# A change to a kernel

A Trainium2 kernel in raw Bass. Each change is traced through the code before it is run; then its result is given, and at the end why.

## The inputs

From the reference program:

~~~python
D_MODEL = 1024
BATCH = 1
SEQ = 1024
DEPTH = 1
DEC_BATCH = 8
DEC_SEQ = 4
PAST_LEN = 2048
PAGE_SIZE = 128
ATT_WIDTH = D_MODEL // 2
CONV_WIDTH = D_MODEL - ATT_WIDTH
DIFF_HEAD_DIM = 64
ATT_V_DIM = 2 * DIFF_HEAD_DIM
N_ATT_HEADS = ATT_WIDTH // ATT_V_DIM
IN_COLS = 3 * ATT_WIDTH + 2 * CONV_WIDTH
CONV_K = 31
N_BUCKETS = 32
MAX_DISTANCE = 128
N_MEM = 256
N_X_HEADS = 4
X_HEAD_DIM = D_MODEL // N_X_HEADS
D_FF = ((8 * D_MODEL + 3 * 256 - 1) // (3 * 256)) * 256
Q_BLOCK = 128
RMS_EPS = 1e-6
LN_EPS = 1e-5
ATT_SCALE = DIFF_HEAD_DIM ** -0.5
X_SCALE = X_HEAD_DIM ** -0.5
kernel_name = "hymba_diffattn_conformer_step"
~~~

The reference program's inputs, by name, type and shape:

~~~text
x_prompt: float32 [1, 1024, 1024]
x_sample: float32 [8, 4, 1024]
mem_prompt: float32 [1, 256, 1024]
cache_k: float32 [1, 160, 128, 4, 128]
cache_v: float32 [1, 160, 128, 4, 128]
state_conv: float32 [1, 8, 30, 512]
cache_mem_k: float32 [1, 8, 256, 4, 256]
cache_mem_v: float32 [1, 8, 256, 4, 256]
page_table: int32 [8, 16]
rel_bias_table: float32 [32, 4]
norm_mix_pre: float32 [1, 1024]
norm_mix_post: float32 [1, 1024]
w_in: float32 [1, 1024, 2560]
lambda_q1: float32 [1, 64]
lambda_k1: float32 [1, 64]
lambda_q2: float32 [1, 64]
lambda_k2: float32 [1, 64]
subln_g: float32 [1, 128]
dw_w: float32 [1, 31, 512]
dw_b: float32 [1, 512]
conv_ln_g: float32 [1, 512]
conv_ln_b: float32 [1, 512]
beta_att: float32 [1, 512]
beta_conv: float32 [1, 512]
w_out: float32 [1, 1024, 1024]
norm_x_pre: float32 [1, 1024]
norm_x_post: float32 [1, 1024]
w_xq: float32 [1, 1024, 1024]
w_xk: float32 [1, 1024, 1024]
w_xv: float32 [1, 1024, 1024]
w_xo: float32 [1, 1024, 1024]
norm_ffn_pre: float32 [1, 1024]
norm_ffn_post: float32 [1, 1024]
w_gate: float32 [1, 1024, 2816]
w_up: float32 [1, 1024, 2816]
w_down: float32 [1, 2816, 1024]
~~~

## The kernel

This version passes the check below. Parts that the changes do not touch are left out, as marked.

~~~python
import math
from contextlib import ExitStack
import numpy as np
import concourse.bass as bass
from concourse import mybir
F32 = mybir.dt.float32
F32R = mybir.dt.float32r
I32 = mybir.dt.int32
ALU = mybir.AluOpType
ACT = mybir.ActivationFunctionType
AX = mybir.AxisListType
ds = bass.ds
P = 128
D = 1024
TP = 1024
DB, DS = 8, 4
TS = DB * DS
T = TP + TS
KT = D // P
CHUNK = T // 3
NH = 4
CT = 4
CK = 31
PAGES = 16
NBUCKET = 32
NMEM = 256
DFF = 2816
QT = TP // P
ROWS = 8
SC = DB * NH * ROWS
SCALE = 64 ** -0.5
XSCALE = 256 ** -0.5
LAM_INIT = 0.8 - 0.6 * math.exp(0.0)
RMS_EPS, LN_EPS = 1e-6, 1e-5
MASKED = -1e30
GROUPS = [8, 8, 6]
PHASES = [("in", 10), ("out", 4), ("mem", 8), ("xq", 4), ("xo", 4),
# ... lines 38 to 44 left out
ALL_TILES = 2 * _n
VROW = {"mix_pre": 0, "mix_post": 8, "x_pre": 16, "x_post": 24, "ffn_pre": 32, "ffn_post": 40,
        "subln": 48, "dw_b": 49, "ln_g": 53, "ln_b": 57, "b_att": 61, "b_conv": 65}
NVEC = 69
# ... lines 49 to 67 left out
def hymba_step(nc, io):
    ctx = ExitStack()
    with ctx:
        def sem(name):
            return ctx.enter_context(nc.semaphore(name))
        base = (nc.sbuf_base + 31) // 32 * 32
        XB = KT * T * 4
        R1, R2A, R2B, R3 = base, base + 2 * XB, base + 3 * XB, base + 4 * XB
        RW = R3 + XB
        RC = RW + 32768
        TB4 = T * 4
        def at(name, shape, dt, off):
            return nc.alloc_sbuf_tensor_at(name, shape, dt, offset=off)
        XH = at("XH", [P, KT, T], F32R, R1)
        XL = at("XL", [P, KT, T], F32R, R1 + XB)
        H = at("H", [P, KT, T], F32, R2A)
        QK = at("QK", [P, KT, T], F32, R2A)
        Y = at("Y", [P, KT, T], F32, R3)
        HH = at("HH", [P, 8, T], F32R, R2A)
        HL = at("HL", [P, 8, T], F32R, R2B)
        RAW = [at(f"RAW{i}", [P, 8, 256], F32, RW + 8192 * i) for i in range(2)]
        WH = [at(f"WH{i}", [P, 8, P], F32R, RW + 16384 + 4096 * i) for i in range(2)]
        WL = [at(f"WL{i}", [P, 8, P], F32R, RW + 24576 + 4096 * i) for i in range(2)]
        IDENT = at("IDENT", [P, P], F32, RC)
        ONES = at("ONES", [P, P], F32, RC + 512)
        VECS = at("VECS", [P, 72], F32, RC + 1024)
        DW = at("DW", [P, 128], F32, RC + 1312)
        SMALL = at("SMALL", [P, 128], F32, RC + 1824)
        BIAST = at("BIAST", [P, NH, 256], F32, RC + 2336)
        TA = at("TA", [P, T], F32, RC + 2336)
        TB = at("TB", [P, T], F32, RC + 2336 + TB4)
        SB15 = at("SB15", [P, NH, 2, DS], F32, RC + 6432)
        NB = at("NB", [TS, DS, NH], F32, RC + 6560)
        KTOK = at("KTOK", [P, QT, P], F32, RC + 6656)
        SNEW = at("SNEW", [TS, SC], F32, RC + 6656)
        B4 = at("B4", [P, 4, NH * ROWS], F32, RC + 6656 + 1024)
        PM = at("PM", [P, SC], F32, RC + 6656 + 2048)
        QBS = at("QBS", [P, NH * (32 + ROWS)], F32, RC + 6656 + 3072)
        SNR = at("SNR", [P, 2, TS], F32, RC + 6656 + 3712)
        VROWS = at("VROWS", [NVEC, P], F32, R1)
        DWROWS = at("DWROWS", [CK * CT, P], F32, R1 + 512)
        LROWS = at("LROWS", [1, 4, 64], F32, R1 + 1024)
        TAB = at("TAB", [NBUCKET + 1, NH], F32, R1 + 2048)
        HOT = at("HOT", [NBUCKET + 1, 1024], F32, R1 + 2304)
        BVEC = at("BVEC", [NH, 384], F32, R1 + 6400)
        STATE = at("STATE", [120, 2, 512], F32, R1 + 8192)
        XIN = [at(f"XIN{i}", [P, D], F32, R3 + 4096 * i) for i in range(4)]
        XSIN = at("XSIN", [TS, D], F32, R3 + 16384)
        GP = at("GP", [P, CT, CK - 1 + TP], F32, R2B)
        GS = at("GS", [P, CT, DB, CK - 1 + DS], F32, R2B + 16864)
        ST = [at(f"ST{i}", [P, T], F32, R2B + 21216 + TB4 * i) for i in range(2)]
        KNEW = at("KNEW", [TS, 512], F32, R2B + 21216 + 2 * TB4)
        VNEW = at("VNEW", [TS, 512], F32, R2B + 21216 + 2 * TB4 + 2048)
        VTOK = at("VTOK", [P, QT, 512], F32, R3)
        CY = at("CY", [P, CT, T], F32, R3 + 16384)
        PT = at("PT", [P, P], I32, R2B + 21216 + 2 * TB4)[64:65, :]
        OTHER = at("OTHER", [TS, DB], F32, RC + 1824 + 352)
        VS = at("VS", [P, NH, TS], F32, R3 + 33280)
        OSB = at("OSB", [P, P], F32, R3 + 33280)
        PG = at("PG", [P, PAGES, 512], F32, R1)
        SD = at("SD", [P, 2, PAGES * P], F32, R1 + 32768)
        CNEW = at("CNEW", [P, CT, TS], F32, R1 + 36864)
        CTOK = at("CTOK", [TS, 2, 512], F32, R1 + 32768)
        KTS = [at(f"KTS{i}", [P, 512], F32, R1 + 49152 + 2048 * i) for i in range(2)]
        VST = [at(f"VST{i}", [P, 8, 32], F32, R1 + 49152 + 1024 * i) for i in range(2)]
        OB = at("OB", [P, 512], F32, R1 + 51200)
        PB = [at("PB0", [P, 2, TP], F32, R1 + 53248), at("PB1", [P, 2, TP], F32, R2B + 21216)]
        WT = at("WT", [P, QT, P], F32, R1 + 61440)
        QZ = at("QZ", [P, 2, P], F32, R1 + 65536)
        QB = at("QB", [P, DB, NH, ROWS], F32, R1 + 66560)
        def norm_scratch(tag, off, off2):
            t = [at(f"{tag}{i}", [P, T], F32, off + TB4 * i) for i in range(4)]
            u = [at(f"{tag}t{i}", [P, T], F32, off2 + TB4 * i) for i in range(2)]
            return t + u
        N0 = [None] + [at(f"N0{i}", [P, T], F32, R3 + 20480 + TB4 * i) for i in range(3)] \
            + [at(f"N0t{i}", [P, T], F32, R2B + 21216 + TB4 * i) for i in range(2)]
        NM = norm_scratch("NM", R2B + 16384, RC + 2336)
        MG = [at(f"MG{i}", [P, T], F32, R2B + 21216 + TB4 * i) for i in range(2)] \
            + [at(f"MGt{i}", [P, T], F32, RC + 2336 + TB4 * i) for i in range(2)]
        SEL = at("SEL", [P, NH, P], F32, R3)
        MRAW = at("MRAW", [P, 2, D], F32, R2B + 8192)
        KMT = at("KMT", [P, KT, NMEM], F32, R2B)
        VM = at("VM", [P, 2, D], F32, R2B + 8192)
        MH = at("MH", [P, KT, NMEM], F32R, R1)
        ML = at("ML", [P, KT, NMEM], F32R, R1 + 8192)
        VMT = at("VMT", [P, KT, NMEM], F32, R1 + 16384)
        KMTOK = at("KMTOK", [P, 2, D], F32, R1 + 24576)
        CKV = [at(f"CKV{i}", [P, 2, D], F32, R1 + 8192 * i) for i in range(2)]
        Q2S = [at(f"Q2S{i}", [P, KT, P], F32, R1 + 16384 + 4096 * i) for i in range(2)]
        XP = [at(f"XP{i}", [P, NH, NMEM], F32, R1 + 24576 + 4096 * i) for i in range(2)]
        XPT = [at(f"XPT{i}", [P, 8, P], F32, R1 + 32768 + 4096 * i) for i in range(2)]
        CKT = [at(f"CKT{i}", [P, 2, NMEM], F32, R1 + 40960 + 2048 * i) for i in range(2)]
        XS = at("XS", [P, NMEM], F32, R1 + 45056)
        OX = at("OX", [P, NMEM], F32, R1 + 46080)
        YZ = at("YZ", [P, KT, DB * (TS + DS)], F32, R1 + 49152)
        PTZ = at("PTZ", [P, 2, NH, DB * (TS + DS)], F32, R1 + 58368)
        HST = [at(f"HST{i}", [P, KT, P], F32, R1 + 4096 * i) for i in range(2)]
        OUTS = [at(f"OUTS{i}", [P, D], F32, R1 + 8192 + 4096 * i) for i in range(2)]
        PS = ctx.enter_context(nc.psum_tensor("PS", [P, 8, 512], F32))
        PSF = PS[:, :, :].rearrange("p b n -> p (b n)")
        hD = nc.dram_tensor("h_spill", (P, KT * T), F32, kind="Internal").ap()
        bD = nc.dram_tensor("bias_rows", (NH, P, 384), F32, kind="Internal").ap()
        EPS, LEPS = SMALL[:, 0:1], SMALL[:, 1:2]
        NLAM = SMALL[:, 2:3]
        LAMW = SMALL[0:1, 4:12]
        GATT = SMALL[:, 12:16]
# ... lines 174 to 177 left out
        RAT = [SMALL[:, 36 + i:37 + i] for i in range(2)]
        DMX, DMXN = SMALL[:, 40:42], SMALL[:, 42:44]
        DNM, DSUM, DSUMN, DRS = (SMALL[:, 80 + 2 * i:82 + 2 * i] for i in range(4))
        XMX = [SMALL[:, 44 + 4 * i:48 + 4 * i] for i in range(2)]
        XNM = [SMALL[:, 52 + 4 * i:56 + 4 * i] for i in range(2)]
        XSUM = [SMALL[:, 60 + 4 * i:64 + 4 * i] for i in range(2)]
        XRS = [SMALL[:, 68 + 4 * i:72 + 4 * i] for i in range(2)]
        XMXS, XNMS, XSUMS, XRSS = (SMALL[:, 76 + i:77 + i] for i in range(4))
        def vec(name, i=0):
            c = VROW[name] + i
            return VECS[:, c:c + 1]
        def bc3(ps_first):
            return PS[:, ps_first:ps_first + 3, 0:CHUNK]
        def slot(h, qb):
            return QT * h + QT - 1 - qb
        def groups(qb):
            return [(0, min(4, qb + 1))] + ([(4, qb + 1)] if qb >= 4 else [])
        def group0(h, qb):
            return 12 * h + (2 * (QT - 1 - qb) if qb >= 4 else 8 + 3 - qb)
        PAGE_BANK = [5, 5, 5, 4, 4, 4, 5, 5]
        def own_columns(ap):
            return ap.rearrange("p c (b w) -> p c b w", w=TS + DS)[:, :, :, 0:DS]
        def tok3(ap):
            return ap.rearrange("p (c n) -> p c n", c=3)
# ... lines 202 to 206 left out
        AHEAD_RAW, AHEAD = 4, 2
# ... lines 208 to 211 left out
        set_pe = sem("set_pe")
        set_v = sem("set_v")
        set_a = sem("set_a")
        bvec_out = sem("bvec_out")
        bias_in = sem("bias_in")
        pt_in = sem("pt_in")
        x_in = [sem(f"x_in{i}") for i in range(4)]
        xs_in = sem("xs_in")
        x_turned = sem("x_turned")
        x_taken_a = sem("x_taken_a")
        x_taken_v = sem("x_taken_v")
        h_spilled = sem("h_spilled")
        h_back = sem("h_back")
        def norm_sems(tag):
            steps = ([] if tag == "mix" else ["y_summed", "y_root", "y_scaled", "h_new", "h_new_v"]) \
                + ([] if tag == "end" else ["squared", "summed", "root"]) + (["scaled"] if tag == "mix" else [])
            return {n: sem(f"{tag}_{n}") for n in steps}
# ... lines 229 to 232 left out
        IN = {"mix": 0, "out": KT, "x": 2 * KT, "xo": 3 * KT, "ffn": 4 * KT}
        OF = {"mix": n_mix, "x": n_x, "ffn": n_ffn}
# ... lines 235 to 286 left out
        YN = {"out": 0, "xo": KT, "d2": 2 * KT}
# ... lines 288 to 321 left out
        SET_BVEC, SET_ALL = 7, 12
        SM_NEG, SM_ALL = 9, 13
        SM_EXP, SM_TURNED = 4, 12
        DEC_ALL = 5
        MGP_VAR, MGP_HEAD, MGP_WIDE = 1, 1 + CT, 1 + CT + NH
        MGA_ROOT, MGA_HEAD, MGA_ROOTH = CT + 1, CT + 1, CT + NH + 2
        MGV_INV, MGV_INVH = CT + 1, 2 * CT + 2
        WIDE_BANK, WIDE_AFTER = (3, 0, 3, 3), (0, 0, 1, 3)
        XSM_ALL = 9
        STORED_MIXER, OUT_STORES = 6, 7
        @block.sync
        def _(sp):
            def pair_in(p, slot, halves, first=False):
                if not first:
                    sp.wait_ge(split_done, 2 * p - 2 + AHEAD_RAW)
                for dst, src in halves:
                    sp.dma_start(dst, src).then_inc(raw_landed[slot], 16)
            def columns(w, slot, col):
                rows = w.rearrange("(k p) n -> p k n", p=P)
                kt = w.shape[0] // P
                return [(RAW[slot][:, a:b, :], rows[:, a:b, ds(col, 256)])
                        for a, b in ((0, kt // 2), (kt // 2, kt))]
            def two(w, slot, col0, w1, col1):
                return [(RAW[slot][:, :, 128 * n:128 * n + 128],
                         x.rearrange("(k p) n -> p k n", p=P)[:, :, ds(c, 128)])
                        for n, (x, c) in enumerate(((w, col0), (w1, col1)))]
            def stream(w, name, col=0):
                with sp.Fori(0, PAIRS[name] // 2) as i:
                    for s in range(2):
                        pair_in(PAIR0[name] + 2 * i + s, s, columns(w, s, col + 512 * i + 256 * s))
            w_in = io["w_in"][0]
            for t in range(4):
                sp.dma_start(XIN[t][:, :], io["x_prompt"][0, P * t:P * t + P, :]).then_inc(x_in[t], 16)
            sp.dma_start(XSIN[:, :], io["x_sample"].rearrange("b t d -> (b t) d")).then_inc(xs_in, 16)
            GA, GG = 3 * 512, 4 * 512
            for p in range(2):
                pair_in(p, p, two(w_in, p, GA + P * p, w_in, GG + P * p), first=True)
            for t in range(4, 8):
                sp.wait_ge(x_turned, t - 3)
                sp.dma_start(XIN[t - 4][:, :], io["x_prompt"][0, P * t:P * t + P, :]).then_inc(x_in[t - 4], 16)
            for p in range(2, 4):
                pair_in(p, p % 2, two(w_in, p % 2, GA + P * p, w_in, GG + P * p))
# ... lines 364 to 372 left out
            def page_in(cache, b, j):
                page = sp.value_load(PT[:, ds(PAGES * b + j, 1)], min_val=0, max_val=n_pages - 1)
                src = cache[0].rearrange("n s h d -> n s (h d)")[ds(page, 1), :, :].rearrange("n s d -> (n s) d")
                sp.dma_start(PG[:, j, :], src).then_inc(pg_in[j], 16)
# ... lines 377 to 412 left out
        def _(pool):
            def store(dst, src, s=outs):
                pool.dma_start(dst, src).then_inc(s, 16)
# ... lines 416 to 422 left out
            pool.memset(LEPS, LN_EPS).then_inc(ones_ok, 1)
            pool.wait_ge(set_v, SET_BVEC)
            pool.dma_start(bD, BVEC[:, :].unsqueeze(1).to_broadcast([NH, P, 384])).then_inc(bvec_out, 16)
            pool.wait_ge(bvec_out, 16)
            pool.dma_start(BIAST[:, :, :], bass.AP(tensor=bD.tensor, offset=127,
                                                   ap=[[383, P], [384 * P, NH], [1, 256]])).then_inc(bias_in, 16)
            pool.wait_ge(x_taken_a, QT + 1)
            pool.wait_ge(x_taken_v, QT)
            pool.dma_start(hD, H[:, :, :].rearrange("p k t -> p (k t)")).then_inc(h_spilled, 16)
            pool.wait_ge(x_turned, QT + 1)
            pool.wait_ge(in_lo, IN["mix"] + KT)
            pool.memset(CY[:, :, :], 0.0).then_inc(ones_ok, 1)
# ... lines 435 to 475 left out
            def residual(norm, first=False):
                if first:
                    pool.wait_ge(h_back, 16)
                for k in range(0, KT, 2):
                    pool.wait_ge(norm["y_scaled"], k + 1)
                    pool.tensor_tensor(H[:, k, :], H[:, k, :], Y[:, k, :], ALU.add).then_inc(norm["h_new"], 1)
# ... lines 482 to 524 left out
        def _(act):
            def copy(dst, src, **kw):
                return act.activation(dst, src, ACT.Copy, **kw)
            def load(dst, src, s=rows_in):
                act.dma_start(dst, src).then_inc(s, 16)
# ... lines 530 to 535 left out
                v = io[name][0].rearrange("(k p) -> k p", p=P)
                load(VROWS[VROW[key]:VROW[key] + v.shape[0], :], v)
            load(DWROWS[:, :], io["dw_w"][0].rearrange("j (c p) -> (j c) p", p=P))
            for n, name in enumerate(("lambda_q1", "lambda_k1", "lambda_q2", "lambda_k2")):
                load(LROWS[:, n, :], io[name])
            load(HOT[:, :], io["hot"][:, 0:1024])
            load(TAB[0:NBUCKET, :], io["rel_bias_table"])
            load(OTHER[:, :], io["other"])
            load(PT, io["page_table"].rearrange("b n -> (b n)").unsqueeze(0), pt_in)
            for a in range(2):
                load(STATE[:, a, :], io["state_conv"][0, 4 * a:4 * a + 4].rearrange("b t c -> (b t) c"), state_in)
            act.wait_ge(set_v, 3)
            act.activation(LAMW[:, 2:4], LAMW[:, 0:2], ACT.Exp).then_inc(set_a, 1)
            with act.Fori(0, 2) as i:
                for j in range(4):
                    act.wait_ge(x_turned, 4 * i + j + 1)
                    copy(H[:, 0:4, ds(512 * i + P * j, P)], PS[:, 2 * j, :].rearrange("p (k t) -> p k t", t=P))\
                        .then_inc(x_taken_a, 1)
            act.wait_ge(x_turned, QT + 1)
            copy(H[:, :, TP:T], PS[:, 0, 0:KT * TS].rearrange("p (k t) -> p k t", t=TS)).then_inc(x_taken_a, 1)
            def root(dst, src, s, width=D, eps=EPS):
                act.activation(dst, src, ACT.Sqrt, scale=1.0 / width, bias=eps).then_inc(s, 1)
            def pre_norm(norm, scratch, joined=True):
                r, sq, pr = scratch[1], scratch[2:4], scratch[4:6]
                for k in range(KT):
                    if joined:
                        act.wait_ge(norm["h_new" if k % 2 == 0 else "h_new_v"], k // 2 + 1)
                    if k >= 2:
                        act.wait_ge(norm["summed"], k - 1)
                    act.activation(sq[k % 2][:, :], H[:, k, :], ACT.Square).then_inc(norm["squared"], 1)
                act.wait_ge(norm["summed"], KT)
                root(tok3(r[:, :]), bc3(3), norm["root"])
                for k in range(KT):
                    act.wait_ge(norm["scaled"], k + 1)
                    copy(XH[:, k, :], pr[k % 2][:, :]).then_inc(in_hi, 1)
            def late_norm(norm, scratch, gain):
                sq = scratch[2:4]
                for k in range(KT):
                    act.wait_ge(norm["h_new" if k % 2 == 0 else "h_new_v"], k // 2 + 1)
                    if k >= 2:
                        act.wait_ge(norm["summed"], k - 1)
                    act.activation(sq[k % 2][:, :], H[:, k, :], ACT.Square).then_inc(norm["squared"], 1)
                    act.activation(XH[:, k, :], H[:, k, :], ACT.Identity, scale=vec(gain, k)).then_inc(in_hi, 1)
                act.wait_ge(norm["summed"], KT)
                root(tok3(TB[:, :]), bc3(3), norm["root"])
            def post_norm(norm, scratch):
                act.wait_ge(norm["y_summed"], 1)
                root(tok3(scratch[0][:, :]), bc3(0), norm["y_root"])
            act.wait_ge(x_taken_v, QT)
            act.wait_ge(x_taken_a, QT + 1)
            act.wait_ge(ones_ok, 4)
            act.wait_ge(set_v, SET_ALL)
            act.wait_ge(bvec_out, 16)
            pre_norm(n_mix, N0, joined=False)
            act.wait_ge(ones_ok, 5)
            for c in range(CT):
                act.activation(CY[:, c, :], CY[:, c, :], ACT.Identity, bias=vec("dw_b", c)).then_inc(cy_ok, 1)
            t0 = TILE0["in"]
            with act.Fori(0, CT) as i:
                act.wait_ge(tile_done, t0 + 2 * i + 1 + AHEAD)
                act.wait_ge(glu_done, 2 * i)
                copy(tok3(ST[0][:, :]), bc3(0)).then_inc(psum_free, 1)
                act.wait_ge(tile_done, t0 + 2 * i + 2 + AHEAD)
                act.activation(tok3(ST[1][:, :]), bc3(3), ACT.Sigmoid).then_inc(psum_free, 1)
# ... lines 600 to 632 left out
            def att_exp(h, qb, m):
                r = qb % 2
                n = P * (qb + 1)
                act.wait_ge(negmax, slot(h, qb) + 1)
                act.activation(PB[r][:, m, 0:n], PSF[:, TP * m:TP * m + n], ACT.Exp, bias=NMX2[r][:, m:m + 1],
                               scale=SCALE, accum_out=SUM2[r][:, m:m + 1]).then_inc(p_done, 1)
            def att_take(h, qb):
                s = slot(h, qb)
                for g, (a, b) in enumerate(groups(qb)):
                    act.wait_ge(w_turned, group0(h, qb) + g + 1)
                    if g == 0:
                        act.wait_ge(pv_done, s)
                    copy(WT[:, a:b, :].rearrange("p a t -> p (a t)"), PS[:, 4, 0:P * (b - a)]).then_inc(wt_ok, 1)
                act.wait_ge(pv_done, s + 1)
                act.wait_ge(rsum, s + 1)
                act.wait_ge(o_turned, s)
                copy(OSB[:, :], PS[:, 5, 0:P], scale=RS2[qb % 2][:, 0:1]).then_inc(o_ok, 1)
            def half_pages(batch, half, a, b):
                for j in range(a, b):
                    act.wait_ge(k_turned, PAGES * batch + 8 * half + j + 1)
                    copy(KTS[j % 2][:, :], PS[:, 6 + j % 2, :]).then_inc(k_taken, 1)
# ... lines 654 to 665 left out
            for src, sums in ((SD, DSUM), (SNR, DSUMN)):
                for g in range(2):
                    act.activation(src[:, g, :], src[:, g, :], ACT.Exp, bias=DNM[:, g:g + 1], scale=SCALE,
                                   accum_out=sums[:, g:g + 1]).then_inc(sm_a, 1)
            for c in range(8):
# ... lines 671 to 705 left out
            def take_y(name):
                t1 = TILE0[name]
                with act.Fori(0, KT // 2) as i:
                    for s in range(2):
                        n = 2 * i + s
                        act.wait_ge(y_added, YN[name] + n)
                        act.wait_ge(tile_done, t1 + n + 1 + AHEAD)
                        act.activation(tok3(TA[:, :]), bc3(3 * s), ACT.Square).then_inc(y_squared, 1)
                        copy(tok3(Y[:, ds(n, 1), :].rearrange("p a t -> p (a t)")), bc3(3 * s)).then_inc(psum_free, 1)
# ... lines 715 to 721 left out
            def mem_tile(i, s, dst):
                act.wait_ge(tile_done, t1 + i + s + 1 + AHEAD)
                copy(dst, PS[:, 3 * s, 0:NMEM]).then_inc(psum_free, 1)
# ... lines 725 to 738 left out
            def stage_query(q):
                copy(Q2S[q % 2][:, :, :], Y[:, :, P * q:P * q + P]).then_inc(q2_ok, 1)
            def cross_pair(i, last):
                for s in range(2):
                    q = 2 * i + s
                    act.wait_ge(x_negmax, q + 1)
                    for h in range(NH):
                        act.activation(XP[s][:, h, :], PSF[:, 1024 * s + NMEM * h:1024 * s + NMEM * (h + 1)], ACT.Exp,
                                       bias=XNM[s][:, h:h + 1], scale=XSCALE, accum_out=XSUM[s][:, h:h + 1])\
                            .then_inc(x_p, 1)
# ... lines 749 to 762 left out
            act.wait_ge(xsm_v, 2)
            act.activation(XS[:, :], PS[:, 0, 0:NMEM], ACT.Exp, bias=XNMS, scale=XSCALE, accum_out=XSUMS)\
                .then_inc(xsm_a, 1)
            for k in range(KT):
# ... lines 767 to 796 left out
        def _(dve):
            def split_at(t_base, i4, v):
                slot = (v // 2) % 2
                t = t_base + 4 * i4 + v
                raw = RAW[slot][:, :, P * (v % 2):P * (v % 2) + P]
                dve.wait_ge(raw_landed[slot], 32 * (t_base // 4 + v // 4 + 1) + 32 * i4)
                dve.wait_ge(tile_done, t + 1)
                dve.tensor_copy(WH[v % 2][:, :, :], raw).then_inc(hi_done, 1)
                dve.wait_ge(hi_done, t + 1)
                dve.tensor_tensor(WL[v % 2][:, :, :], raw, WH[v % 2][:, :, :].bitcast(F32), ALU.subtract)\
                    .then_inc(split_done, 1)
            dve.sem_inc(split_done, AHEAD_RAW)
            dve.wait_ge(rows_in, 16 * 20)
            for n in range(2):
                dve.tensor_tensor_reduce(LROWS[:, 2 * n, :], LROWS[:, 2 * n, :], LROWS[:, 2 * n + 1, :], 1.0, 0.0,
                                         ALU.mult, ALU.add, LAMW[:, n:n + 1]).then_inc(set_v, 1)
            dve.memset(TAB[NBUCKET:NBUCKET + 1, :], 1.0).then_inc(set_v, 1)
            dve.wait_ge(set_a, 1)
            dve.tensor_tensor(LAMW[:, 4:5], LAMW[:, 3:4], LAMW[:, 2:3], ALU.subtract).then_inc(set_v, 1)
            dve.wait_ge(set_v, 4)
            dve.tensor_scalar(LAMW[:, 5:6], LAMW[:, 4:5], -LAM_INIT, None, ALU.add).then_inc(set_v, 1)
            dve.wait_ge(set_pe, 2)
            dve.tensor_copy(VECS[:, 0:NVEC], PS[:, 6, 0:NVEC]).then_inc(set_v, 1)
            dve.wait_ge(set_pe, 3)
            dve.tensor_copy(BVEC[:, :], PS[0:NH, 7, 0:384]).then_inc(set_v, 1)
            dve.wait_ge(set_pe, 2)
            dve.tensor_copy(DW[:, 0:CK * CT], PS[:, 6, P:P + CK * CT]).then_inc(set_v, 1)
            dve.wait_ge(set_v, 8)
            dve.wait_ge(set_pe, 4)
            for j in range(2):
                dve.tensor_copy(SB15[:, :, j, :], PS[:, 5, 0:16].rearrange("p (q h) -> p h q", h=NH))
            dve.tensor_copy(NB[:, :, :], PS[0:TS, 5, 16:32].rearrange("p (q h) -> p q h", h=NH))
            dve.tensor_copy(NLAM, PS[:, 5, 32:33]).then_inc(set_v, 1)
            dve.tensor_scalar(GATT, VECS[:, VROW["b_att"]:VROW["b_att"] + NH], vec("subln"), 1.0 - LAM_INIT,
                              ALU.mult, ALU.mult).then_inc(set_v, 1)
            for a in range(2):
                dve.wait_ge(set_pe, 5 + a)
                dve.tensor_copy(GS[:, :, 4 * a:4 * a + 4, 0:CK - 1],
                                PS[:, 4 - a, 0:480].rearrange("p (c b t) -> p c b t", c=CT, b=4)).then_inc(set_v, 1)
            with dve.Fori(0, 2) as i:
                for j in range(4):
                    dve.wait_ge(x_turned, 4 * i + j + 1)
                    dve.tensor_copy(H[:, 4:8, ds(512 * i + P * j, P)],
                                    PS[:, 2 * j + 1, :].rearrange("p (k t) -> p k t", t=P)).then_inc(x_taken_v, 1)
            def pre_norm(name, scratch, gain):
                norm, first = OF[name], IN[name]
                r, pr = scratch[1], scratch[4:6]
                dve.wait_ge(norm["root"], 1)
                dve.reciprocal(r[:, :], r[:, :]).then_inc(inverse, 1)
                dve.wait_ge(inverse, {"mix": 1, "x": 3, "ffn": 5}[name])
                def low(k):
                    dve.wait_ge(in_hi, first + k + 1)
                    dve.tensor_tensor(XL[:, k, :], pr[k % 2][:, :], XH[:, k, :].bitcast(F32), ALU.subtract)\
                        .then_inc(in_lo, 1)
                for k in range(KT):
                    if k >= 2:
                        dve.wait_ge(in_lo, first + k - 1)
                    dve.scalar_tensor_tensor(out=pr[k % 2][:, :], in0=H[:, k, :], scalar=vec(gain, k), in1=r[:, :],
                                             op0=ALU.mult, op1=ALU.mult).then_inc(norm["scaled"], 1)
                    if k >= 1:
                        low(k - 1)
                low(KT - 1)
            def late_norm(norm, name, gain):
                for k in range(KT):
                    dve.wait_ge(in_hi, IN[name] + k + 1)
                    dve.scalar_tensor_tensor(out=XL[:, k, :], in0=H[:, k, :], scalar=vec(gain, k),
                                             in1=XH[:, k, :].bitcast(F32), op0=ALU.mult, op1=ALU.subtract)\
                        .then_inc(in_lo, 1)
                dve.wait_ge(norm["root"], 1)
                dve.reciprocal(TB[:, :], TB[:, :]).then_inc(inverse, 1)
                dve.wait_ge(inverse, {"x": 3, "ffn": 5}[name])
            def post_norm(norm, scratch, gain, spills=16):
                r = scratch[0]
                dve.wait_ge(norm["y_root"], 1)
                dve.reciprocal(r[:, :], r[:, :]).then_inc(inverse, 1)
                dve.wait_ge(inverse, {"mix_post": 2, "x_post": 4, "ffn_post": 6}[gain])
                for k in range(KT):
                    dve.scalar_tensor_tensor(out=Y[:, k, :], in0=Y[:, k, :], scalar=vec(gain, k), in1=r[:, :],
                                             op0=ALU.mult, op1=ALU.mult).then_inc(norm["y_scaled"], 1)
                    for n in ([k - 1] if k % 2 == 0 and k else [k] if k == KT - 1 else []):
                        dve.wait_ge(norm["y_scaled"], n + 1)
                        dve.wait_ge(h_back, spills)
                        dve.tensor_tensor(H[:, n, :], H[:, n, :], Y[:, n, :], ALU.add).then_inc(norm["h_new_v"], 1)
# ... lines 880 to 894 left out
            def conv(j):
                dve.wait_ge(conv_step, 8 * j)
                for c in range(CT):
                    w = DW[:, ds(CT * j + c, 1)]
                    dve.scalar_tensor_tensor(out=CY[:, c, 0:TP], in0=GP[:, c, ds(j, TP)], scalar=w,
                                             in1=CY[:, c, 0:TP], op0=ALU.mult, op1=ALU.add).then_inc(conv_step, 1)
                    y = CY[:, c, TP:T].rearrange("p (b t) -> p b t", t=DS)
                    dve.scalar_tensor_tensor(out=y, in0=GS[:, c, :, ds(j, DS)], scalar=w, in1=y,
                                             op0=ALU.mult, op1=ALU.add).then_inc(conv_step, 1)
# ... lines 904 to 911 left out
            def att_out(h, qb):
                s = slot(h, qb)
                dve.wait_ge(o_turned, s + 1)
                dve.tensor_copy(QK[:, ds(NH + h, 1), P * qb:P * qb + P].rearrange("p a t -> p (a t)"),
                                PS[:, 4, 0:P]).then_inc(att_ok, 1)
# ... lines 917 to 941 left out
            def stage_batch(b):
                dve.tensor_copy(QBS[:, :].rearrange("p (h w) -> p h w", w=32 + ROWS)[:, :, 0:ROWS],
                                QB[:, ds(b, 1), :, :].rearrange("p a h r -> p (a h) r")).then_inc(qbs_ok, 1)
            def scores_out(i, e):
                rows = slice(32 * (e // 2), 32 * (e // 2) + 32)
                for first, last in ((0, 3), (3, 6), (6, 8)):
                    a = 1024 * (e % 2) + P * first
                    w = P * (last - first)
                    dve.wait_ge(s_done, PAGES * 4 * i + 8 * e + last)
                    dve.tensor_copy(SD[rows, ds(i, 1), a:a + w].rearrange("p g n -> p (g n)"),
                                    PS[rows, PAGE_BANK[first], P:P + w]).then_inc(s_taken, 1)
# ... lines 953 to 1039 left out
            def low_conv(c):
                dve.wait_ge(in_hi, IN["out"] + c + 1)
                dve.scalar_tensor_tensor(out=XL[:, NH + c, :], in0=CY[:, c, :], scalar=vec("b_conv", c),
                                         in1=XH[:, NH + c, :].bitcast(F32), op0=ALU.mult, op1=ALU.subtract)\
                    .then_inc(in_lo, 1)
# ... lines 1045 to 1058 left out
                def tile(i, v, ahead):
                    if ahead:
                        split_at(t1, i, v + 2)
                    n = 4 * i + v
                    if accumulate:
                        dst = Y[:, ds(n, 1), :].rearrange("p a t -> p (a t)") if not isinstance(n, int) else Y[:, n, :]
                        dve.wait_ge(tile_done, t1 + n + 1 + AHEAD)
                        dve.tensor_tensor(tok3(dst), bc3(3 * (v % 2)), tok3(dst), ALU.add).then_inc(psum_free, 1)
                    dve.wait_ge(y_squared, YN[name] + n + 1)
                    dve.wait_ge(y_added, YN[name] + n)
                    dve.tensor_tensor(TB[:, :], TB[:, :], TA[:, :], ALU.add).then_inc(y_added, 1)
# ... lines 1070 to 1095 left out
            def cross_weights(q, s):
                dve.wait_ge(xs_done, q + 1)
                sc = PSF[:, 1024 * s:1024 * s + 1024].rearrange("p (h n) -> p h n", h=NH)
                dve.tensor_reduce(XMX[s], sc, AX.X, ALU.max).then_inc(xq_v, 1)
                dve.wait_ge(xq_v, 2 * q + 1)
                dve.tensor_scalar(XNM[s], XMX[s], -XSCALE, None, ALU.mult).then_inc(x_negmax, 1)
                dve.wait_ge(x_p, NH * q + NH)
                dve.reciprocal(XRS[s], XSUM[s]).then_inc(xq_v, 1)
                dve.wait_ge(xq_v, 2 * q + 2)
                dve.tensor_tensor(XP[s][:, :, :], XP[s][:, :, :], XRS[s].unsqueeze(2).to_broadcast([P, NH, NMEM]),
                                  ALU.mult).then_inc(x_pn, 1)
            def cross_out(q, first_token):
                dve.wait_ge(x_pv, q + 1)
                dve.tensor_copy(Y[:, :, ds(first_token, P)],
                                PS[:, 6:8, :].rearrange("p a (k t) -> p (a k) t", t=P)).then_inc(x_out, 1)
# ... lines 1111 to 1198 left out
        def _(pe):
            pe.sem_inc(tile_done, AHEAD)
            def turn(dst, src):
                k = src.shape[0]
                return pe.transpose(dst, src, IDENT[0:k, 0:k])
            def tile(t, u, xh, xl, kt=KT, chunks=3, width=CHUNK):
                pe.wait_ge(split_done, t + 1 + AHEAD_RAW)
                pe.wait_ge(psum_free, t + 1)
                for c in range(chunks):
                    cols = slice(width * c, width * c + width)
                    out = PS[:, 3 * u + c, 0:width]
                    for k in range(kt):
                        pe.matmul(out, WH[u][:, k, :], xh[:, k, cols], start=(k == 0), stop=False)
                        pe.matmul(out, WH[u][:, k, :], xl[:, k, cols], start=False, stop=False)
                        mm = pe.matmul(out, WL[u][:, k, :], xh[:, k, cols], start=False, stop=(k == kt - 1))
                mm.then_inc(tile_done, 1)
            def first_tile(t, xh, xl, arrives, kt=KT, order=None):
                pe.wait_ge(split_done, t + 1 + AHEAD_RAW)
                pe.wait_ge(psum_free, t + 1)
                for n in range(kt):
                    arrives(n)
                    k = order[n] if order else n
                    for c in range(3):
                        cols = slice(CHUNK * c, CHUNK * c + CHUNK)
                        out = PS[:, c, 0:CHUNK]
                        pe.matmul(out, WH[0][:, k, :], xh[:, k, cols], start=(n == 0), stop=False)
                        pe.matmul(out, WH[0][:, k, :], xl[:, k, cols], start=False, stop=False)
                        mm = pe.matmul(out, WL[0][:, k, :], xh[:, k, cols], start=False, stop=(n == kt - 1))
                mm.then_inc(tile_done, 1)
            def input_of(name):
                def wait(k):
                    pe.wait_ge(in_hi, IN[name] + k + 1)
                    pe.wait_ge(in_lo, IN[name] + k + 1)
                return wait
            def project(name, xh, xl, arrives=None, order=None, **kw):
                first = 0
                if arrives is not None:
                    first_tile(TILE0[name], xh, xl, arrives, order=order, **kw)
                    tile(TILE0[name] + 1, 1, xh, xl, **kw)
                    first = 1
                with pe.Fori(first, PAIRS[name]) as i:
                    for u in range(2):
                        tile(TILE0[name] + 2 * i + u, u, xh, xl, **kw)
            pe.wait_ge(ident_ok, 2)
            pe.wait_ge(ones_ok, 1)
            pe.wait_ge(rows_in, 16 * 20)
            turn(PS[:, 6, 0:NVEC], VROWS[:, :]).then_inc(set_pe, 1)
            turn(PS[:, 6, P:P + CK * CT], DWROWS[:, :]).then_inc(set_pe, 1)
            pe.wait_ge(set_v, 5)
            pe.matmul(PS[0:NH, 7, 0:384], TAB[:, :], HOT[:, 0:384], start=True, stop=True).then_inc(set_pe, 1)
            for q in range(DS):
                pe.matmul(PS[:, 5, NH * q:NH * q + NH], HOT[:, 384 + P * q:512 + P * q], TAB[:, :],
                          start=True, stop=True)
                pe.matmul(PS[0:TS, 5, 16 + NH * q:16 + NH * q + NH], HOT[:, 896 + TS * q:896 + TS * q + TS], TAB[:, :],
                          start=True, stop=True)
            pe.matmul(PS[:, 5, 32:33], ONES[0:1, :], LAMW[:, 5:6], start=True, stop=True).then_inc(set_pe, 1)
            pe.wait_ge(state_in, 32)
            for a in range(2):
                for c in range(CT):
                    x = turn(PS[:, 4 - a, 120 * c:120 * c + 120], STATE[:, a, P * c:P * c + P])
                x.then_inc(set_pe, 1)
            pe.wait_ge(set_v, SET_ALL)
            with pe.Fori(0, 2) as i:
                pe.wait_ge(x_taken_a, 4 * i)
                pe.wait_ge(x_taken_v, 4 * i)
                for j in range(4):
                    pe.wait_ge(x_in[j], 16 * i + 16)
                    for k in range(KT):
                        x = turn(PS[:, 2 * j + k // 4, P * (k % 4):P * (k % 4) + P], XIN[j][:, P * k:P * k + P])
                    x.then_inc(x_turned, 1)
            pe.wait_ge(xs_in, 16)
            pe.wait_ge(x_taken_a, QT)
            for k in range(KT):
                x = turn(PS[:, 0, TS * k:TS * k + TS], XSIN[:, P * k:P * k + P])
            x.then_inc(x_turned, 1)
            def sum_over_channels(first, src, start, stop):
                for c in range(3):
                    mm = pe.matmul(PS[:, first + c, 0:CHUNK], ONES[:, :], src[:, CHUNK * c:CHUNK * c + CHUNK],
                                   start=start, stop=stop)
                return mm
            def pre_norm(norm, scratch):
                pe.wait_ge(x_taken_v, QT)
                for k in range(KT):
                    pe.wait_ge(norm["squared"], k + 1)
                    sum_over_channels(3, scratch[2 + k % 2], k == 0, k == KT - 1).then_inc(norm["summed"], 1)
            pre_norm(n_mix, N0)
            t0 = TILE0["in"]
            first_tile(t0, XH, XL, input_of("mix"))
            tile(t0 + 1, 1, XH, XL)
            with pe.Fori(1, CT) as i:
                for u in range(2):
                    tile(t0 + 2 * i + u, u, XH, XL)
            with pe.Fori(0, NH) as i:
                for u in range(2):
                    tile(t0 + 8 + 2 * i + u, u, XH, XL)
                    pe.wait_ge(kv_staged, 2 * i + u + 1)
                    pe.wait_ge(kv_taken, 2 * i + u)
                    for b in range(QT):
                        x = turn(PS[:, 6 + b // 4, P * (b % 4):P * (b % 4) + P], ST[u][:, P * b:P * b + P])
                    x.then_inc(kv_turned, 1)
            with pe.Fori(0, NH // 2) as i:
# ... lines 1300 to 1302 left out
            for h in range(NH):
                turn(PS[0:TS, 6, P * h:P * h + P], QK[:, h, TP:T])
                x = turn(PS[0:TS, 7, P * h:P * h + P], VS[:, h, :])
            x.then_inc(new_turned, 1)
            pe.wait_ge(new_taken, 2)
            pe.wait_ge(cnew_ok, 1)
            for c in range(CT):
                turn(PS[0:CK - 1, 6, P * c:P * c + P], GP[:, c, TP:TP + CK - 1])
                x = turn(PS[0:TS, 7, P * c:P * c + P], CNEW[:, c, :])
            x.then_inc(conv_turned, 1)
            pe.wait_ge(qb_ok, 2)
# ... lines 1314 to 1318 left out
            def scores(h, qb):
                s = slot(h, qb)
                n = P * (qb + 1)
                pe.wait_ge(qz_ok, 2 * s + 2)
                pe.wait_ge(p_done, 2 * s)
                for m in range(2):
                    for a in range(0, n, 512):
                        w = min(512, n - a)
                        x = pe.matmul(PS[:, 2 * m + a // 512, 0:w], QZ[:, m, :],
                                      QK[:, ds(h, 1), a:a + w].rearrange("p a t -> p (a t)"), start=True, stop=True)
                x.then_inc(qk_done, 1)
            def weigh(h, qb, pages_read=None):
# ... lines 1331 to 1334 left out
                def turn_group(g, a, b):
                    pe.wait_ge(wt_ok, g0 + g)
                    for k in range(a, b):
                        x = turn(PS[:, 4, P * (k - a):P * (k - a) + P], PB[qb % 2][:, 0, P * k:P * k + P])
                    x.then_inc(w_turned, 1)
                def values(g, a, b):
                    pe.wait_ge(wt_ok, g0 + g + 1)
                    for k in range(a, b):
                        x = pe.matmul(PS[:, 5, 0:P], WT[:, k, :], VTOK[:, k, ds(P * h, P)],
                                      start=(k == 0), stop=(k == qb))
                    return x
# ... lines 1346 to 1354 left out
            def turn_out(h, qb):
                pe.wait_ge(o_ok, slot(h, qb) + 1)
                turn(PS[:, 4, 0:P], OSB[:, :]).then_inc(o_turned, 1)
            def page_scores(i, e, j):
                b, half = 4 * i + e // 2, e % 2
# ... lines 1360 to 1373 left out
            def key_pages(i, e):
                b, half = 4 * i + e // 2, e % 2
                for j in range(8):
# ... lines 1377 to 1381 left out
                    for h in range(NH):
                        x = turn(PS[:, 6 + j % 2, P * h:P * h + P], PG[:, r, P * h:P * h + P])
                    x.then_inc(k_turned, 1)
                    if j == 0 and e:
# ... lines 1386 to 1400 left out
            pe.wait_ge(k_taken, DB * PAGES)
            turn(PS[:, 6, 0:P], B4[:, :, :].rearrange("p b c -> p (b c)"))
            for g in range(2):
                x = turn(PS[:, 6, P + TS * g:P + TS * g + TS], SNEW[:, P * g:P * g + P])
            x.then_inc(sm_p, 1)
            pe.wait_ge(p_done, 2 * 2 * QT)
# ... lines 1407 to 1410 left out
            for c in range(8):
                pe.wait_ge(sm_a, max(SM_EXP, SM_EXP + c - 1))
                for k in range(4):
                    a = 512 * (c % 4) + P * k
                    x = turn(PS[:, 6 + c % 2, P * k:P * k + P], SD[:, c // 4, a:a + P])
                x.then_inc(sm_p, 1)
            pe.wait_ge(sm_v, 12)
            for g in range(2):
                x = turn(PS[0:TS, 5, P * g:P * g + P], SNR[:, g, :])
            x.then_inc(sm_p, 1)
            pe.wait_ge(sm_v, SM_ALL)
            def value_pages(h, e):
                b, half = e // 2, e % 2
                pe.wait_ge(v_staged, QT * h + e + 1 - 2 * QT)
                for j in range(8):
                    r = 8 * half + j
                    pe.wait_ge(pg_in[r], 16 * DB + 16 * (4 * h - 8 + b) + 16)
                    pe.matmul(PS[32 * b:32 * b + 32, 7, :], VST[half][:, j, :], PG[:, r, :],
                              start=(r == 0), stop=(r == PAGES - 1)).then_inc(v_used, 1)
            with pe.Fori(2, NH) as h:
# ... lines 1431 to 1441 left out
                for n in range(NH):
                    x = turn(PS[:, 6, P * n:P * n + P], OB[:, P * n:P * n + P])
                x.then_inc(ob_turned, 1)
            pe.wait_ge(ob_out, 2)
# ... lines 1446 to 1469 left out
            def post_norm(norm, name):
                pe.wait_ge(y_added, YN[name] + KT)
                sum_over_channels(0, TB, True, True).then_inc(norm["y_summed"], 1)
            pe.wait_ge(mem_in, 16)
            for k in range(KT):
                if k >= 2:
                    pe.wait_ge(mem_lo, k - 1)
                for a in range(2):
                    x = turn(PS[:, 6 + k % 2, P * a:P * a + P], MRAW[:, a, P * k:P * k + P])
                x.then_inc(mem_turned, 1)
            post_norm(n_x, "out")
# ... lines 1481 to 1483 left out
            for n in range(4):
# ... lines 1485 to 1487 left out
                for k in range(KT):
                    x = turn(PS[:, 6 + k // 4, P * (k % 4):P * (k % 4) + P], src[:, k, P * (n % 2):P * (n % 2) + P])
                x.then_inc(memkv_turned, 1)
            pre_norm(n_x, NM)
# ... lines 1492 to 1495 left out
            def cross_scores(q, s):
                pe.wait_ge(q2_ok, q + 1)
                if not isinstance(q, int) or q >= 2:
                    pe.wait_ge(x_p, NH * (q - 1))
                for h in range(NH):
                    for k in range(2):
                        x = pe.matmul(PSF[:, 1024 * s + NMEM * h:1024 * s + NMEM * h + NMEM], Q2S[s][:, 2 * h + k, :],
                                      KMT[:, 2 * h + k, :], start=(k == 0), stop=(k == 1))
                x.then_inc(xs_done, 1)
            def cross_values(q, s):
                pe.wait_ge(x_pn, q + 1)
                pe.wait_ge(x_ptok, q)
                for h in range(NH):
                    for k in range(2):
                        n = 2 * h + k
                        x = turn(PS[:, 4 + n // 4, P * (n % 4):P * (n % 4) + P], XP[s][:, h, P * k:P * k + P])
                x.then_inc(x_pt, 1)
                pe.wait_ge(x_ptok, q + 1)
# ... lines 1514 to 1531 left out
            def memory_scores(n):
                b, h = divmod(n, NH)
                pe.wait_ge(ck_taken, n + 1)
                for d in range(2):
                    x = pe.matmul(PS[32 * h:32 * h + 32, 0, 0:NMEM], YZ[:, 2 * h + d, TS * b:TS * b + TS],
                                  CKT[n % 2][:, d, :], start=(b == 0 and d == 0), stop=(b == DB - 1 and d == 1))
                return x
            for b in range(DB):
                pe.wait_ge(ck_in[b % 2], 16 * (b // 2) + 16)
                for h in range(NH):
# ... lines 1542 to 1544 left out
                    for d in range(2):
                        for a in range(2):
                            c = 2 * h + d
                            x = turn(PS[:, 4 + n % 2, NMEM * d + P * a:NMEM * d + P * a + P],
                                     CKV[b % 2][:, a, P * c:P * c + P])
                    x.then_inc(ck_turned, 1)
# ... lines 1551 to 1554 left out
            for a in range(2):
                x = turn(PS[:, 1, P * a:P * a + P], XS[:, P * a:P * a + P])
            x.then_inc(xsm_p, 1)
            pe.wait_ge(xsm_v, 6)
# ... lines 1559 to 1567 left out
            for a in range(2):
                x = turn(PS[:, 3, P * a:P * a + P], OX[:, P * a:P * a + P])
            x.then_inc(xsm_p, 1)
            project("xo", XH, XL, input_of("xo"))
# ... lines 1572 to 1575 left out
            def hidden_of(first):
                def wait(k):
                    pe.wait_ge(hid_hi, first + k + 1)
                    pe.wait_ge(hid_lo, first + k + 1)
                return wait
# ... lines 1581 to 1586 left out
            with pe.Fori(0, QT // 2) as i:
                for s in range(2):
                    pe.wait_ge(e_staged, 2 * i + s + 1)
                    pe.wait_ge(e_taken, 2 * i)
                    for k in range(KT):
                        x = turn(PS[:, 4 * s + k // 4, P * (k % 4):P * (k % 4) + P], HST[s][:, k, :])
                    x.then_inc(e_turned, 1)
            for k in range(KT):
                x = turn(PS[0:TS, 6 + k // 4, P * (k % 4):P * (k % 4) + P], H[:, k, TP:T])
            x.then_inc(e_turned, 1)
_INS = ["x_prompt", "x_sample", "mem_prompt", "cache_k", "cache_v", "state_conv", "cache_mem_k", "cache_mem_v",
# ... lines 1598 to 1601 left out
_OUTS = [("y_prompt", (1, TP, D)), ("y_sample", (DB, DS, D)), ("k_prompt", (1, 1, TP, NH, P)),
# ... lines 1603 to 1605 left out
def kernel(**inputs):
# ... lines 1607 to 1611 left out
    for name in _INS + ["hot", "other"]:
        a = {"hot": hot, "other": other}[name] if name in ("hot", "other") else np.ascontiguousarray(inputs[name])
        arrays[f"in_{name}"] = a
        io[name] = nc.dram_tensor(f"in_{name}", a.shape, mybir.dt.from_np(a.dtype), kind="ExternalInput").ap()
    for name, shape in _OUTS:
        io[name] = nc.dram_tensor(f"out_{name}", shape, F32, kind="ExternalOutput").ap()
# ... lines 1618 to 1621 left out
~~~

## The check

Each version is built for the chip and then run in the instruction-level simulator with its race detector on. The run must end, and the outputs must be finite and agree with the reference within bounds. A version can fail by a data race, a semaphore race, a deadlock, NaN or inf, wrong values, a read of memory that it has not written, or a refusal by the build. The simulator fills memory that was never written with NaN and refuses most reads of bytes that still belong to an earlier tile.

## Change 1, to the kernel above

~~~diff
--- before.py
+++ after.py
@@ -544,8 +544,6 @@
             load(PT, io["page_table"].rearrange("b n -> (b n)").unsqueeze(0), pt_in)
             for a in range(2):
                 load(STATE[:, a, :], io["state_conv"][0, 4 * a:4 * a + 4].rearrange("b t c -> (b t) c"), state_in)
-            act.wait_ge(set_v, 3)
-            act.activation(LAMW[:, 2:4], LAMW[:, 0:2], ACT.Exp).then_inc(set_a, 1)
             with act.Fori(0, 2) as i:
                 for j in range(4):
                     act.wait_ge(x_turned, 4 * i + j + 1)
@@ -553,6 +551,8 @@
                         .then_inc(x_taken_a, 1)
             act.wait_ge(x_turned, QT + 1)
             copy(H[:, :, TP:T], PS[:, 0, 0:KT * TS].rearrange("p (k t) -> p k t", t=TS)).then_inc(x_taken_a, 1)
+            act.wait_ge(set_v, 3)
+            act.activation(LAMW[:, 2:4], LAMW[:, 0:2], ACT.Exp).then_inc(set_a, 1)
             def root(dst, src, s, width=D, eps=EPS):
                 act.activation(dst, src, ACT.Sqrt, scale=1.0 / width, bias=eps).then_inc(s, 1)
             def pre_norm(norm, scratch, joined=True):
@@ -565,6 +565,8 @@
                     act.activation(sq[k % 2][:, :], H[:, k, :], ACT.Square).then_inc(norm["squared"], 1)
                 act.wait_ge(norm["summed"], KT)
                 root(tok3(r[:, :]), bc3(3), norm["root"])
+                act.wait_ge(bvec_out, 16)
+                act.wait_ge(set_v, SET_ALL)
                 for k in range(KT):
                     act.wait_ge(norm["scaled"], k + 1)
                     copy(XH[:, k, :], pr[k % 2][:, :]).then_inc(in_hi, 1)
@@ -584,8 +586,6 @@
             act.wait_ge(x_taken_v, QT)
             act.wait_ge(x_taken_a, QT + 1)
             act.wait_ge(ones_ok, 4)
-            act.wait_ge(set_v, SET_ALL)
-            act.wait_ge(bvec_out, 16)
             pre_norm(n_mix, N0, joined=False)
             act.wait_ge(ones_ok, 5)
             for c in range(CT):
@@ -806,6 +806,11 @@
                 dve.tensor_tensor(WL[v % 2][:, :, :], raw, WH[v % 2][:, :, :].bitcast(F32), ALU.subtract)\
                     .then_inc(split_done, 1)
             dve.sem_inc(split_done, AHEAD_RAW)
+            with dve.Fori(0, 2) as i:
+                for j in range(4):
+                    dve.wait_ge(x_turned, 4 * i + j + 1)
+                    dve.tensor_copy(H[:, 4:8, ds(512 * i + P * j, P)],
+                                    PS[:, 2 * j + 1, :].rearrange("p (k t) -> p k t", t=P)).then_inc(x_taken_v, 1)
             dve.wait_ge(rows_in, 16 * 20)
             for n in range(2):
                 dve.tensor_tensor_reduce(LROWS[:, 2 * n, :], LROWS[:, 2 * n, :], LROWS[:, 2 * n + 1, :], 1.0, 0.0,
@@ -833,11 +838,6 @@
                 dve.wait_ge(set_pe, 5 + a)
                 dve.tensor_copy(GS[:, :, 4 * a:4 * a + 4, 0:CK - 1],
                                 PS[:, 4 - a, 0:480].rearrange("p (c b t) -> p c b t", c=CT, b=4)).then_inc(set_v, 1)
-            with dve.Fori(0, 2) as i:
-                for j in range(4):
-                    dve.wait_ge(x_turned, 4 * i + j + 1)
-                    dve.tensor_copy(H[:, 4:8, ds(512 * i + P * j, P)],
-                                    PS[:, 2 * j + 1, :].rearrange("p (k t) -> p k t", t=P)).then_inc(x_taken_v, 1)
             def pre_norm(name, scratch, gain):
                 norm, first = OF[name], IN[name]
                 r, pr = scratch[1], scratch[4:6]
@@ -1240,6 +1240,21 @@
                     for u in range(2):
                         tile(TILE0[name] + 2 * i + u, u, xh, xl, **kw)
             pe.wait_ge(ident_ok, 2)
+            with pe.Fori(0, 2) as i:
+                pe.wait_ge(x_taken_a, 4 * i)
+                pe.wait_ge(x_taken_v, 4 * i)
+                for j in range(4):
+                    pe.wait_ge(x_in[j], 16 * i + 16)
+                    for k in range(KT):
+                        x = turn(PS[:, 2 * j + k // 4, P * (k % 4):P * (k % 4) + P], XIN[j][:, P * k:P * k + P])
+                    x.then_inc(x_turned, 1)
+            pe.wait_ge(xs_in, 16)
+            pe.wait_ge(x_taken_a, QT)
+            for k in range(KT):
+                x = turn(PS[:, 0, TS * k:TS * k + TS], XSIN[:, P * k:P * k + P])
+            x.then_inc(x_turned, 1)
+            pe.wait_ge(x_taken_a, QT + 1)
+            pe.wait_ge(x_taken_v, QT)
             pe.wait_ge(ones_ok, 1)
             pe.wait_ge(rows_in, 16 * 20)
             turn(PS[:, 6, 0:NVEC], VROWS[:, :]).then_inc(set_pe, 1)
@@ -1257,20 +1272,6 @@
                 for c in range(CT):
                     x = turn(PS[:, 4 - a, 120 * c:120 * c + 120], STATE[:, a, P * c:P * c + P])
                 x.then_inc(set_pe, 1)
-            pe.wait_ge(set_v, SET_ALL)
-            with pe.Fori(0, 2) as i:
-                pe.wait_ge(x_taken_a, 4 * i)
-                pe.wait_ge(x_taken_v, 4 * i)
-                for j in range(4):
-                    pe.wait_ge(x_in[j], 16 * i + 16)
-                    for k in range(KT):
-                        x = turn(PS[:, 2 * j + k // 4, P * (k % 4):P * (k % 4) + P], XIN[j][:, P * k:P * k + P])
-                    x.then_inc(x_turned, 1)
-            pe.wait_ge(xs_in, 16)
-            pe.wait_ge(x_taken_a, QT)
-            for k in range(KT):
-                x = turn(PS[:, 0, TS * k:TS * k + TS], XSIN[:, P * k:P * k + P])
-            x.then_inc(x_turned, 1)
             def sum_over_channels(first, src, start, stop):
                 for c in range(3):
                     mm = pe.matmul(PS[:, first + c, 0:CHUNK], ONES[:, :], src[:, CHUNK * c:CHUNK * c + CHUNK],
@@ -1281,6 +1282,7 @@
                 for k in range(KT):
                     pe.wait_ge(norm["squared"], k + 1)
                     sum_over_channels(3, scratch[2 + k % 2], k == 0, k == KT - 1).then_inc(norm["summed"], 1)
+            pe.wait_ge(set_v, SET_ALL)
             pre_norm(n_mix, N0)
             t0 = TILE0["in"]
             first_tile(t0, XH, XL, input_of("mix"))
~~~

### Trace

1. Hunks in order.
   - ACT: the `set_v` 3 wait and the LAMW Exp (`set_a`) move from before the x copies to after the copy of `H[:, :, TP:T]`.
   - ACT `pre_norm`: gains waits `bvec_out` 16 and `set_v` SET_ALL after the root, before the `XH` copies.
   - ACT: the same two waits are removed ahead of `pre_norm(n_mix, ...)`.
   - DVE: the x copy loop (odd banks to `H[:, 4:8]`, `x_taken_v`) moves ahead of the setup.
   - PE: x and XSIN transposes (banks 0-7, `x_turned`) move ahead of setup, with added waits `x_taken_a` 9 and `x_taken_v` 8. The old `set_v` SET_ALL wait now stands before `pre_norm(n_mix, N0)`.

2. Does the wait graph still have a start and an end? PE needs `ident_ok` 2 and `x_in[j]` 16, neither tied to `set_v`. Trip i=0: waits of 0, then `x_turned` 1..4. ACT and DVE copy at 1..4, giving both taken counts 4. SP's second loads wait `x_turned` 1..4. Trip i=1: PE waits 4 and 4, `x_in` 32, reaching `x_turned` 8. XSIN waits `x_taken_a` 8 and gives 9; ACT copies it, `x_taken_a` 9. PE's added waits of 9 and 8 are met.

3. Setup after that. DVE: `rows_in` 320, two reduces and a memset, `set_v` 3. ACT, past its x copies, runs Exp, `set_a` 1. DVE reaches 5. PE has done `set_pe` 1, 2, waits `set_v` 5, then 3, 4, 5, 6. DVE: VECS 6, BVEC 7, DW 8, NLAM 9, GATT 10, GS 11 and 12. SET_ALL is 12, so it is reached. Pool at `set_v` 7 sends BVEC, giving `bvec_out` 16. None of these producers waits for a norm.

4. Could PE's setup hit a bank still being read from x? Setup writes banks 6, 7, 5, 4, 3. DVE's last x read is bank 7, ACT's are 6 and then 0. The waits `x_taken_a` QT+1 and `x_taken_v` QT precede `turn(PS[:, 6, 0:NVEC], ...)`, so every such read has completed.

5. Inside the x block the old SET_ALL wait protected setup readers; setup now follows, and nothing of it is in PSUM. XSIN writes bank 0 after ACT's eighth copy, while DVE may still read bank 7: a different bank, which the Trainium skill's PSUM page permits.

6. Within setup: DVE reads bank 6 at `set_pe` 2 while PE writes 7 or 5; it reads 5 at `set_pe` 4 while PE writes 4; it reads 4 at 5 while PE writes 3. Distinct banks each time.

7. Norm sums write banks 3, 4, 5, which DVE reads for GS and SB15. PE's moved `pe.wait_ge(set_v, SET_ALL)` stands directly before `pre_norm(n_mix, N0)`; the last GS copy gives 12. The SB15 copies carry no increment but precede NLAM's in DVE's FIFO. Covered.

8. ACT now squares before SET_ALL. Destinations are N01 and N02, R3+24704 to R3+33152. XIN ends at R3+16384 and XSIN at R3+20480; setup rows lie at R1. Squares read H after `x_taken_v` 8 and `x_taken_a` 9, and use no PSUM. From k=2 they wait for `summed`, hence for PE. EPS is covered by `ones_ok` 4.

9. XH covers R1 to R1+33792: VROWS, DWROWS, LROWS, HOT, TAB, BVEC (R1+6400) and STATE. Is anything still reading when XH is written? PE's and DVE's setup reads are done by `set_v` 12, with the last STATE transpose behind `set_pe` 6. The BVEC DMA is done at `bvec_out` 16. Both waits stand before the XH loop. XL starts at R1+33792 and waits on `in_hi`.

10. DVE writes H at R2A, ending at R2B; its setup writes LROWS, TAB and BVEC in R1, GS at R2B+16864, and VECS, DW, SMALL, SB15 and NB above RC. No overlap. VECS as scalar later: `dve.wait_ge(set_v, 8)` covers its completion, as the same-engine warning requires. DVE's own H reads come after `norm["root"]`, which descends from ACT's `x_taken_v` wait.

11. Is LAMW ordered? Exp waits `set_v` 3; DVE's subtract waits `set_a` 1; PE's read waits `set_v` 5. ACT reads `vec("dw_b")` after SET_ALL in `pre_norm`. Pool's spill still waits both taken counts.

12. Semaphore meanings: each of `set_v`, `set_a`, `x_taken_*` and `x_turned` has one incrementing engine in the printed lines and only rises. Left-out lines do not decide these points.

13. Weighing: no fault found. The riskiest new access is PE's setup transpose into bank 6 behind x readers, closed by the two added taken waits; next is XH over BVEC, closed by `act.wait_ge(bvec_out, 16)`. The forecast is that the version should pass.

Verdict before the run: it passes the check (chance of passing: 94 in 100).

### Result

The version passed the check.

## Why change 1 passed

A near version failed with a data race:

~~~text
PsumBankConflict: PSUM bank conflict (core 0): DVE READ(PS) and the earlier PE WRITE(PS) both use PSUM bank 5, partitions 0-31, and nothing orders them: the earlier instruction is PE instruction #95 and engine DVE is only synchronized with PE instructions through #84.
Prior Instruction I-7019 :  PE Matmult out=[dt.float32@PS_set+2560:[[4096, 128], [1, 352]]] in=[dt.float32@N01_117_set+704:[[1056, 128], [1, 352]], dt.float32@ONES_63_set:[[128, 128], [1, 128]]] start_tensor_calc=True stop_tensor_calc=False tile_size=(128, 128) tile_position=(0, 0)  update:S[mix_summed]++1
[cut]
~~~

From that version to this one:

~~~diff
--- before.py
+++ after.py
@@ -1283,4 +1283,5 @@
                     pe.wait_ge(norm["squared"], k + 1)
                     sum_over_channels(3, scratch[2 + k % 2], k == 0, k == KT - 1).then_inc(norm["summed"], 1)
+            pe.wait_ge(set_v, SET_ALL)
             pre_norm(n_mix, N0)
             t0 = TILE0["in"]
~~~

The easiest place to break is PSUM bank 5. Setup leaves there what DVE copies out into `SB15`, `NB` and `NLAM`. With setup moved behind the x block, the next PE work is `sum_over_channels(3, ...)`, which writes banks 3, 4 and 5. ACT no longer holds its squares back until `SET_ALL`, so only `pe.wait_ge(set_v, SET_ALL)` before `pre_norm(n_mix, N0)` keeps PE behind those copies. `SET_ALL` is 12 and is reached by the second `GS` copy. The earlier copies are ahead of it in DVE's strict FIFO.

The near version lacks exactly that line. Its message names a matmul from N01, which is `scratch[2]`, at offset +2560 = 5 × 512, bank 5. The input offset +704 = 2 × 352 makes it chunk c=2, and the start flag makes it k=0. The DVE read is not named by id. It is likely one of the `SB15`, `NB` or `NLAM` copies.

The deciding rule, from the message and the PSUM page, is that two engines on one bank and quadrant need an order. The same `SET_ALL` wait holds banks 3 and 4, which the `GS` copies read. Setup's own writes over the banks of the x block are held by `pe.wait_ge(x_taken_a, QT + 1)` and `pe.wait_ge(x_taken_v, QT)`. The overwrite of the setup rows by XH is held by ACT's two moved waits. No run shows either being removed.

On a chip. No chip run of this version is shown, and a pass in the simulator leaves that open.

The trace in hindsight. The forecast was right. Step 7 decided it: the sums write banks 3, 4 and 5 while DVE may still owe the `GS` and `SB15` copies, and the moved `SET_ALL` wait closes that. Recounted: `set_v` ends at 12, `x_taken_a` at 9, `x_taken_v` at 8, XH spans 33792 bytes, and N01 to N02 spans R3+24704 to R3+33152. Step 13 ranked the bank 6 transpose and XH over BVEC as riskiest. The near version's run shows the bank 5 wait of step 7 to be needed. The pass settles, for the simulator, that the wait graph of steps 2 and 3 ends. Step 12 counted the incrementing engines in the printed lines only and held that the left-out lines do not decide; the printed code alone cannot confirm that.

To carry over. When a setup phase is moved to just before a phase that reuses its PSUM banks, list each bank that another engine still has to copy out. Then check that the writing engine waits, directly or through another engine's wait and later signal, for each copying engine's last such copy before its first new write.
